# A change to a kernel

A Trainium2 kernel in Tile. Each change is traced through the code before it is run; then its result is given, and at the end why.

## The inputs

From the reference program:

~~~python
D_MODEL = 1024
BATCH = 1
SEQ = 1024
DEPTH = 2
HEAD_DIM = 64
NSA_HEADS = 8
NSA_GROUPS = 2
NSA_HPG = NSA_HEADS // NSA_GROUPS
CMP_BLOCK = 32
CMP_STRIDE = 16
CMP_HIDDEN = 256
SEL_BLOCK = 64
N_SEL = 8
WINDOW = 512
FORCE_BONUS = 1e4
DSA_HEADS = 8
IDX_HEADS = 4
IDX_DIM = 64
DSA_TOPK_MAX = 256
Q_BLOCK = 128
N_BUCKETS = 32
T5_MAX_DIST = 128
N_ATTN_HEADS = NSA_HEADS + DSA_HEADS
LRU_WIDTH = 512
LRU_BLOCKS = 8
LRU_BLOCK_DIM = LRU_WIDTH // LRU_BLOCKS
CONV_WIDTH = 4
LRU_C = 8.0
MLSTM_HEADS = 4
MLSTM_DIM = 128
MLSTM_WIDTH = MLSTM_HEADS * MLSTM_DIM
MLSTM_CHUNK = 64
PLE_DIM = 256
RMS_EPS = 1e-6
NEG = -1e30
N_EVEN = (DEPTH + 1) // 2
N_ODD = DEPTH // 2
NSA_WIDTH = NSA_HEADS * HEAD_DIM
DSA_WIDTH = DSA_HEADS * HEAD_DIM
NSA_KV = NSA_GROUPS * HEAD_DIM
ATTN_SPLITS = (NSA_WIDTH, 6 * NSA_KV, 3 * NSA_HEADS, NSA_WIDTH,
               DSA_WIDTH, HEAD_DIM, HEAD_DIM, IDX_HEADS * IDX_DIM, IDX_DIM, IDX_HEADS, DSA_WIDTH)
ATTN_IN = sum(ATTN_SPLITS)
~~~

The reference program's inputs, by name, type and shape:

~~~text
x: float32 [1, 1024, 1024]
p: float32 [2, 1, 1024, 256]
norm_g: float32 [2, 1024]
final_g: float32 [1024]
ple_w: float32 [2, 256, 1024]
ple_gate_w: float32 [2, 1024, 1024]
t5_table: float32 [32, 16]
attn_w_in: float32 [1, 1024, 3292]
attn_w_out: float32 [1, 1024, 1024]
cmp_pos_k: float32 [1, 32, 64]
cmp_w1_k: float32 [1, 2048, 256]
cmp_w2_k: float32 [1, 256, 64]
cmp_pos_v: float32 [1, 32, 64]
cmp_w1_v: float32 [1, 2048, 256]
cmp_w2_v: float32 [1, 256, 64]
rec_w_in: float32 [1, 1024, 3592]
rec_w_out: float32 [1, 1024, 1024]
lru_conv_w: float32 [1, 4, 512]
lru_conv_b: float32 [1, 512]
lru_wa: float32 [1, 8, 64, 64]
lru_ba: float32 [1, 512]
lru_wx: float32 [1, 8, 64, 64]
lru_bx: float32 [1, 512]
lru_lambda: float32 [1, 512]
mlstm_conv_w: float32 [1, 4, 1024]
mlstm_conv_b: float32 [1, 1024]
mlstm_b_i: float32 [1, 4]
mlstm_b_f: float32 [1, 4]
~~~

## The kernel

This version passes the check below. Parts that the changes do not touch are left out, as marked.

~~~python
import math
from contextlib import ExitStack
import numpy as np
import concourse.bass as bass
import concourse.tile as tile
from concourse import mybir
from concourse._compat import with_exitstack
F32 = mybir.dt.float32
F32R = mybir.dt.float32r
BF = mybir.dt.bfloat16
I32 = mybir.dt.int32
AF = mybir.ActivationFunctionType
OP = mybir.AluOpType
AX = mybir.AxisListType
S = 1024
D = 1024
KT = 8
NT = 8
BIG = 1e30
INF = 3e38
AHEAD, MID = 6, 2
STEPS = (2, 3)
WARM = 14
LOAD, PREP = 1, 5
LB = 5
GAP = 6
FILL = (0, 0, 0, 1)
PT = 6
LATER = (((40, 30), (80, 30)), ((40, 30), (40, 30), (0, 0)))
HOLD = {1: 4, 2: 5}
PRI = 0
TINY = 1.1754943508222875e-38
EPS = 1e-6
C_ID, C_W, C_CM, C_FORCE, C_ANY, C_TRI, C_LAST, C_MLC, C_END = 0, 128, 512, 640, 768, 769, 897, 1025, 1153
def rd(ap):
    return ap.bitcast(F32)
class Pinned:
    def __init__(self, tc, eng):
        self.tc, self.eng = tc, eng
    def __getattr__(self, name):
        def call(*args, **kw):
            return self.tc.keep_in_program_order(getattr(self.eng, name)(*args, **kw))
        return call
@with_exitstack
def trunk_kernel(ctx: ExitStack, tc: tile.TileContext, a, out):
    nc = tc.nc
    T, V, A, G = nc.tensor, nc.vector, nc.scalar, nc.gpsimd
    const = ctx.enter_context(tc.tile_pool(name="const", bufs=1))
    wq = nc.gpsimd
    h1 = ctx.enter_context(tc.tile_pool(name="h1", bufs=8))
    dram = ctx.enter_context(tc.tile_pool(name="dram", bufs=1, space=bass.MemoryType.DRAM))
    def wide(pool, shape, dt=F32, name="wide"):
        return pool.tile(list(shape), dt, name=name, tag="wide")
    def tmp(dt=F32, name="tmp", shape=(128, 512)):
        return tmpp.tile(list(shape), dt, name=name, tag="tmp")
    def mm2(name="mm2"):
        return psum.tile([128, 1024], F32, name=name, tag="mm", bufs=2)
    def mm1(name="mm1"):
        return psum.tile([128, 512], F32, name=name, tag="m1", bufs=3)
    def mmn(name):
        return psum.tile([128, 512], F32, name=name, tag="n1", bufs=1)
    scopes = {}
    def enter(name, **kw):
        scopes[name] = ExitStack()
        return scopes[name].enter_context(tc.tile_pool(name=name, reuse_waits="tile", **kw))
    def leave(*names):
        for n in names:
            scopes.pop(n).close()
# ... lines 69 to 72 left out
    bigp = enter("big", bufs=7)
    wts, stage = enter("wts", bufs=3), 3
    small = enter("small", bufs=1)
    tmpp = enter("tmp0", bufs=5)
    def big(dt=F32, name="big", shape=(128, 1024)):
        return bigp.tile(list(shape), dt, name=name, tag="big")
    def key(dt=F32R, name="key"):
        return l0.tile([128, 1024], dt, name=name, tag="key", bufs=5)
    cst = const.tile([128, 128], F32, name="cst")
    cst0 = l0.tile([128, C_TRI - C_W], F32, name="cst0")
    ident = cst[:, C_ID:C_ID + 128]
    gn = const.tile([128, 3, KT], F32, name="gn")
    ones = const.tile([128, 1], F32, name="ones")
    V.memset(ones, 1.0)
    zero = const.tile([128, 1], F32, name="zero")
    V.memset(zero, 0.0)
    junkc = const.tile([128, 1], F32, name="junkc")
    lo, hi = slice(0, 64), slice(64, 128)
    def split(h, l, src, eng=V):
        A.activation(h, src, AF.Copy)
        eng.tensor_tensor(l, src, rd(h), op=OP.subtract)
    HALF = (slice(0, 512), slice(512, 1024))
    def square_sum(x, acc):
        sq = tmp(name="sq")[:, :x.shape[1]]
        A.activation(sq, x, AF.Square)
        if acc is None:
            return sq
        V.tensor_tensor(sq, acc, sq, OP.add)
        return sq
    def rstd(parts, table):
        ps = mmn("ps_ss")
        n = parts[0].shape[1] // 128
        for t in range(n):
            for j, acc in enumerate(parts):
                T.matmul(ps[:, t:t + 1], acc[:, t * 128:(t + 1) * 128], ones, start=j == 0, stop=j == len(parts) - 1)
        v = small.tile([128, 3, n], F32, name="rs", bufs=2)
        V.tensor_scalar(v[:, 0], ps[:, :n], 1.0 / D, EPS, op0=OP.mult, op1=OP.add)
# ... lines 110 to 116 left out
        for _ in range(1 if table else 3):
# ... lines 118 to 122 left out
    def along(v):
        r = mmn("ps_rs")
        for t in range(v.shape[1]):
            T.matmul(r[:, t * 128:(t + 1) * 128], v[:, t:t + 1].to_broadcast([128, 128]), ident, start=True, stop=True)
        return r
    def halves(pool, name):
        w = [wide(pool, (128, 2, 2, 512), F32R, name) for _ in range(KT // 2)]
        return [(w[k // 2][:, k % 2, 0], w[k // 2][:, k % 2, 1]) for k in range(KT)]
    def scaled(x, g, k, h, l):
        A.activation(h, x, AF.Copy, scale=gn[:, g, k:k + 1])
        V.scalar_tensor_tensor(l, x, gn[:, g, k:k + 1], rd(h), op0=OP.mult, op1=OP.subtract)
    def norms(acc, cols, rows, i, table=False, later=0):
        c = rstd(acc, table)
        V.tensor_copy(cols[:, i * 4:i * 4 + 4], c)
        with tc.high_priority(offset=-later):
            A.activation(rows[:, HALF[i]], along(c), AF.Copy)
    def weights(src, shape, dst=None, space=None):
        a, b = shape
        wh, wl = dst or (wts.tile([128, 1024], F32R, name="wh", tag="wh"),
                         wts.tile([128, 1024], F32R, name="wl", tag="wl"))
        step = max(1, 512 // b)
        for i in range(0, a, step):
            m = min(step, a - i) * b
            w = space or wts.tile([128, 512], F32, name="w", tag="w", bufs=stage)
            wq.dma_start(w[:, :m].rearrange("p (a b) -> p a b", b=b), src[:, i:min(a, i + step)])
            split(wh[:, i * b:i * b + m], wl[:, i * b:i * b + m], w[:, :m], G)
        return [(wh[:, i * b:i * b + b], wl[:, i * b:i * b + b]) for i in range(a)]
    def mm3(ps, wh, wl, xh, xl, first, last):
        T.matmul(ps, wh, xh, start=first, stop=False)
        T.matmul(ps, wh, xl, start=False, stop=False)
        T.matmul(ps, wl, xh, start=False, stop=last)
    def proj(src, X, nk=KT, w=None):
        w = w or weights(src, (nk, 128))
        ps = mm2("ps_proj")
        for c, sl in enumerate(HALF):
            for k in range(nk):
                mm3(ps[:, sl], *w[k], *X[c][k], k == 0, k == nk - 1)
        return ps
    def tokens(X, t, k):
        sl = slice(t % 4 * 128, t % 4 * 128 + 128)
        h, l = X[t // 4][k]
        return h[:, sl], l[:, sl]
    def pair(dt=F32R, n=("kh", "kl")):
        return big(dt, n[0]), big(dt, n[1])
    def times_norm(ps, scale=1.0):
        for sl in HALF:
            t = tmp(name="pn")
            V.scalar_tensor_tensor(t, ps[:, sl], scale, nrow[:, sl], op0=OP.mult, op1=OP.mult)
            yield sl, t
    def stack_q(ps, dst):
        for sl, t in times_norm(ps):
            for e in range(2):
                own, oth = slice(e * 64, e * 64 + 64), slice(64 - e * 64, 128 - e * 64)
                A.activation(dst[e][own, sl], t[own], AF.Copy)
                V.tensor_tensor(dst[e][oth, sl], t[own], rd(dst[e][own, sl]), OP.subtract)
    def stack_k(t, own, kh, kl):
        oth = slice(64 - own.start, 128 - own.start)
        A.activation(kh[own], t[own], AF.Copy)
        A.activation(kh[oth], t[own], AF.Copy)
        V.tensor_tensor(kl[own], t[own], rd(kh[own]), OP.subtract)
        V.tensor_tensor(kl[oth], t[own], rd(kh[own]), OP.subtract)
    def stack_hl(t, own, k):
        oth = slice(64 - own.start, 128 - own.start)
        A.activation(k[own], t[own], AF.Copy)
        V.tensor_tensor(k[oth], t[own], rd(k[own]), OP.subtract)
    nc.gpsimd.dma_start(gn, a["gn"])
    nc.gpsimd.dma_start(cst, a["cst"][:, :C_W])
    nc.gpsimd.dma_start(cst0, a["cst"][:, C_W:C_TRI])
    wbx = xp.tile([128, 4224], F32R, name="wbx", tag="x")
    wb = []
    ncol = const.tile([128, NT], F32, name="ncol")
    nrow = const.tile([128, S], F32, name="nrow")
    A.activation(ncol[:, :1], zero, AF.Sqrt)
    X = [halves(h1, "x0") for _ in range(2)]
    xin, win = [], []
    def load_x(i, k):
        x = key(F32, "x") if len(xin) < 5 else big(name="x")
        xin.append(x.rearrange("p (a b) -> p a b", a=2))
        nc.sync.dma_start(xin[-1], a["x"][k:k + 2, :, HALF[i]].rearrange("k p s -> p k s"))
    def load_wb(w, n):
        w = w[:, :n * 348].rearrange("p (a b) -> p a b", a=n)
        nc.sync.dma_start(w, a["wb"][:, len(win):len(win) + n, :])
        win.extend(w[:, j] for j in range(n))
    load_x(0, 0)
    for j in range(2):
        load_wb(wts.tile([128, 512], F32, name="w", tag="w", bufs=stage), 1)
    load_x(0, 2)
    load_wb(small.tile([128, 1024], F32, name="wb", tag="bt"), 2)
    load_x(0, 4)
    load_wb(big(name="wb"), 2)
    load_x(0, 6)
    load_wb(big(name="wb"), 2)
    for k in range(0, KT, 2):
        load_x(1, k)
    idle = rel.tile([128, 512], BF, name="idle", tag="relu")
    V.memset(idle, 0.0)
    ps = mmn("ps_idle")
    for _ in range(WARM):
        T.matmul(ps, idle[:, :128], idle, start=True, stop=True)
    PV, PA = Pinned(tc, V), Pinned(tc, A)
    part = lambda i, k: xin[4 * i + k // 2][:, k % 2]
    def scale_tile(i, k):
        h, l = X[i][k]
        PA.activation(h, part(i, k), AF.Copy, scale=gn[:, 0, k:k + 1])
        PV.scalar_tensor_tensor(l, part(i, k), gn[:, 0, k:k + 1], rd(h), op0=OP.mult, op1=OP.subtract)
    def square(i, k, acc):
        sq = tmp(name="sq")
        PA.activation(sq, part(i, k), AF.Square)
        if acc is not None:
            PV.tensor_tensor(sq, acc, sq, OP.add)
        return sq
    for k in range(KT):
        b = wbx[:, k * 696:k * 696 + 696] if k < 6 else big(F32R, "wb")
        wb.append((b[:, :348], b[:, 348:696]))
        PA.activation(wb[k][0], win[k], AF.Copy)
        G.tensor_tensor(wb[k][1], win[k], rd(wb[k][0]), op=OP.subtract)
        scale_tile(0, k)
    acc = None
    for k in range(KT):
        acc = square(0, k, acc)
        scale_tile(1, k)
    norms([acc], ncol, nrow, 0, True)
    acc = None
    for k in range(KT):
        acc = square(1, k, acc)
    norms([acc], ncol, nrow, 1, True)
    tok = l0.tile([128, NT, 348], F32, name="tok")
    gate, wi = tok[:, :, 320:344], tok[:, :, 344:]
    banks = [m[:, sl] for m in (mm2("ps_tok"), mm2("ps_tok")) for sl in HALF] + [mm1("ps_tok") for _ in range(3)]
    for t in range(NT):
        ps = banks[t] if t < 7 else mm2("ps_tok")
        for k in range(KT):
            mm3(ps[:, :348], *tokens(X, t, k), *wb[k], k == 0, k == KT - 1)
        A.activation(tok[:, t], ps[:, :348], AF.Copy, scale=ncol[:, t:t + 1])
    A.activation(gate, gate, AF.Sigmoid)
    A.activation(junkc, gate[:, NT - 1, :1], AF.Exp)
    V.tensor_scalar(wi, wi, 0.0625, None, op0=OP.mult)
    sm = small.tile([128, 288], F32, name="sm")
    nc.sync.dma_start(sm, a["sm"])
    pos, w2 = sm[:, :32].rearrange("p (a b) -> p a b", a=2), sm[:, 32:288].rearrange("p (a b c) -> p a b c", a=2, b=2)
    t5 = tmp(name="t5", shape=(96, 32))
    nc.sync.dma_start(t5, a["t5"])
    tb = small.tile([96, 16], F32, name="tb")
    tbb = small.tile([97, 16], BF, name="tbb")
    tbp = small.tile([96, 16], BF, name="tbp")
    ohb = small.tile([97, 2, 383], BF, name="ohb", tag="bt")
    nc.gpsimd.dma_start(ohb, a["oh"])
    V.memset(tbb[96:97], BIG)
    V.tensor_tensor(tb, t5[:, 16:], t5[:, :16], OP.subtract)
    for c in range(3):
        V.tensor_copy(tbp, tb)
        V.tensor_copy(tbb[c * 32:c * 32 + 32], tbp[c * 32:c * 32 + 32])
        V.tensor_tensor(tb, tb, tbp, OP.subtract)
    bd = dram.tile([16, 128, 385], F32, name="bd")
    bd1 = dram.tile([16, 384], F32, name="bd1")
    ps = mm1("ps_b")
    T.matmul(ps[:16, :383], tbb, ohb[:, 1], start=True, stop=True)
    brow = tmp(name="brow", shape=(16, 384))
    A.activation(brow[:, :383], ps[:16, :383], AF.Copy)
    nc.sync.dma_start(bd1[:, :383], brow[:, :383])
    for g in range(0, 16, 4):
        nc.scalar.dma_start(bd[g:g + 4, :, :383].rearrange("h p c -> p h c"),
                          bd1[g:g + 4, :383].unsqueeze(0).to_broadcast([128, 4, 383]))
    biasc = l0.tile([128, 8, 120], F32, name="biasc")
    G.memset(biasc[:, :, :48], 0.0)
    G.memset(biasc[:, :, 63:], BIG)
    ps = mm1("ps_bc")
    for i in range(15):
        c = i - 8
        T.matmul(ps[:, i * 16:(i + 1) * 16], ohb[:, 0, 96 - 16 * c:224 - 16 * c], tbb, start=True, stop=True)
    A.activation(biasc[:, :, 48:63], ps[:, :240].rearrange("p (j h) -> p h j", h=16)[:, :8], AF.Copy)
    qi = []
    for c in range(2):
        q2 = pair(n=("qi", "qi"))
        stack_q(proj(a["wa"][c], X), q2)
        qi += q2
    ps = proj(a["wa"][2], X)
    ki, kb = pair(), key()
    for sl, t in times_norm(ps):
        stack_k(t, lo, ki[0][:, sl], ki[1][:, sl])
        stack_hl(t, hi, kb[:, sl])
    def fetched(c):
        wh, wl = (wts.tile([128, 1024], F32R, name=n, tag=n) for n in ("wh", "wl"))
        parts = []
        for i in range(2):
            sl = slice(i * 512, i * 512 + 512)
            w = wts.tile([128, 512], F32, name="w", tag="w", bufs=stage)
            wq.dma_start(w.rearrange("p (a b) -> p a b", b=128), a["wa"][c][:, i * 4:i * 4 + 4])
            def part(w=w, sl=sl):
                PA.activation(wh[:, sl], w, AF.Copy)
                G.tensor_tensor(wl[:, sl], w, rd(wh[:, sl]), op=OP.subtract)
            parts.append(part)
        return [(wh[:, k * 128:k * 128 + 128], wl[:, k * 128:k * 128 + 128]) for k in range(KT)], parts
    chunks = list(range(7, 23)) + [3, 4, 6, 5]
    got = [fetched(chunks[0]), fetched(chunks[1])]
    ready = [f for _, parts in got for f in parts]
    xall = xp.tile([128, 4224], F32, name="xall", tag="x")
    mall = l0.tile([128, 4224], BF, name="mall")
    xs, ms = {}, {}
    POOL = ()
    for t in range(2, NT):
        n = 128 * (t + 1)
        xs[t] = xall[:, 64 * t * (t + 1) - 384:64 * t * (t + 1) - 384 + n]
        ms[t] = mall[:, 64 * t * (t + 1) - 384:64 * t * (t + 1) - 384 + n]
        for h in range(4):
            for c in range(0, n, 512):
                m = min(512, n - c)
                ps = mm1("ps_idx")
                for i in range(2):
                    T.matmul(ps[:, :m], qi[h][:, t * 128:(t + 1) * 128], ki[i][:, c:c + m], start=i == 0, stop=i == 1)
                x = xs[t][:, c:c + m]
                e = V
                r = rel.tile([128, 512], F32, name="relu", tag="relu")
                PA.activation(r[:, :m], ps[:, :m], AF.Relu)
                if h == 0:
                    e.tensor_scalar(x, r[:, :m], wi[:, t, 0:1], None, op0=OP.mult)
                else:
                    e.scalar_tensor_tensor(x, r[:, :m], wi[:, t, h:h + 1], x, op0=OP.mult, op1=OP.add)
        if ready:
            ready.pop(0)()
        V.tensor_tensor(xs[t][:, n - 128:], xs[t][:, n - 128:], cst0[:, C_CM - C_W:C_CM - C_W + 128], OP.add)
    qd = dram.tile([4, NT, 64, 2, 4, 128], F32, name="qd")
    zd = dram.tile([8, 128, S], F32, name="zd")
    ks, kw = [key(), key()], [key(), key()]
    def keys_of_groups(t, dst, sl):
        stack_hl(t, lo, dst[0][:, sl])
        stack_hl(t, hi, dst[1][:, sl])
    ACT_T = (2, 5, 7)
    thr = const.tile([128, 6], F32, name="thr")
    for t in range(2, NT):
        V.memset(thr[:, t - 2:t - 1], 128 * (t + 1) - (511.5 if t in ACT_T else 255.5))
    cnt = const.tile([128, 6], F32, name="cnt")
    pre = const.tile([128, 6], I32, name="pre")
    cand = const.tile([128, 6], I32, name="cand")
    ncand = const.tile([128, 6], F32, name="ncand")
    keep = const.tile([128, 6], I32, name="keep")
    kth = const.tile([128, 6], F32, name="kth")
    junk = xp.tile([128, 1024], BF, name="junk")
    junka = xp.tile([128, 1024], mybir.dt.int8, name="junka")
    bigc = const.tile([128, 1], F32, name="bigc")
    V.memset(bigc, BIG)
    def count(x, thresh, op, dst):
        PV.tensor_scalar(junk[:, :x.shape[1]], x, thresh, None, op0=op, op1=OP.add, accum_out=dst)
    def search_step(bit, fill):
        PV.tensor_scalar(cand, pre, 1 << bit, None, op0=OP.bitwise_xor)
        for t in range(2, NT):
            j = slice(t - 2, t - 1)
            c = cand[:, j].bitcast(F32)
            if t in ACT_T:
                PA.activation(junka[:, :128 * (t + 1)], xs[t], AF.Sign, bias=c, scale=-1.0, accum_out=cnt[:, j])
            else:
                count(xs[t], c, OP.is_lt, cnt[:, j])
        for f in fill:
            f()
        PV.tensor_tensor(keep, cnt, thr, OP.is_le)
        PV.copy_predicated(pre, keep, cand)
    def search_end():
        PV.tensor_scalar(ncand, pre.bitcast(F32), -1.0, None, op0=OP.mult)
        PV.tensor_tensor(kth, pre.bitcast(F32), ncand, OP.max)
        PV.tensor_scalar(kth, kth, TINY, None, op0=OP.is_ge)
        PV.tensor_tensor(kth, kth, pre.bitcast(F32), OP.mult)
    def choose(t):
        j = slice(t - 2, t - 1)
        n = 128 * (t + 1)
        w = big(name="tk")
        PV.tensor_scalar(w[:, :n], xs[t], kth[:, j], INF, op0=OP.is_lt, op1=OP.mult)
        PV.tensor_tensor_reduce(w[:, :n], w[:, :n], xs[t], 1.0, INF, OP.add, OP.min, kth[:, j])
        count(xs[t], kth[:, j], OP.is_gt, cnt[:, j])
        PV.tensor_scalar(cnt[:, j], cnt[:, j], -1.0, 256.0, op0=OP.mult, op1=OP.add)
        PV.tensor_scalar(junk[:, :n], xs[t], kth[:, j], None, op0=OP.is_equal)
        rank = w
        PV.tensor_tensor_scan(rank[:, :n], junk[:, :n], zero.to_broadcast([128, n]), 0.0, op0=OP.add, op1=OP.max)
        PV.scalar_tensor_tensor(rank[:, :n], rank[:, :n], cnt[:, j], junk[:, :n], op0=OP.is_le, op1=OP.mult)
        PV.scalar_tensor_tensor(xs[t], xs[t], kth[:, j], rank[:, :n], op0=OP.is_gt, op1=OP.add)
        A.activation(ms[t], xs[t], AF.Identity, bias=bigc, scale=-BIG)
    def store_q(c, q2, t0, n):
        for i in range(2):
            for e in range(2):
                nc.sync.dma_start(qd[c // 2, t0:t0 + n, :, i, (c % 2) * 2 + e, :].rearrange("t d q -> d t q"),
                                  rd(q2[i][e * 64:e * 64 + 64, :n * 128]).rearrange("d (t q) -> d t q", t=n))
    def half_proj(ps, w, i, out):
        for k in range(KT):
            mm3(ps, *w[k], *X[i][k], k == 0, k == KT - 1)
        V.tensor_tensor(out, ps, nrow[:, HALF[i]], OP.mult)
    def q_done(c, t):
        q2 = pair(n=("qst", "qst"))
        PA.activation(q2[0], t, AF.Copy)
        G.tensor_tensor(q2[1], t, rd(q2[0]), op=OP.subtract)
        store_q(c, q2, 0, NT)
    def z_done(c, t):
        PA.activation(t, t, AF.Silu)
        nc.sync.dma_start(zd[c], t)
    for t in range(2, NT):
        count(xs[t], 0.0, OP.is_ge, cnt[:, t - 2:t - 1])
    PV.tensor_scalar(pre, cnt, 255.5, -1.0, op0=OP.is_lt, op1=OP.mult)
    bits = list(range(30, -1, -1))
    ends = [[2], [7], [6], [5], [4, 3]]
    todo = []
    for n, c in enumerate(chunks[:16]):
        ps = proj(None, X, w=got[n][0])
        if n + 2 < len(chunks):
            got.append(fetched(chunks[n + 2]))
            todo += got[-1][1]
        m = min(len(bits), STEPS[n % len(STEPS)])
        for i in range(m):
            k = -(-len(todo) // (m - i))
            search_step(bits.pop(0), todo[:k])
            todo = todo[k:]
        for f in todo:
            f()
        if not bits:
            if m:
                search_end()
# ... lines 436 to 438 left out
        if c < 15:
            PV.scalar_tensor_tensor(t, ps, -0.125, nrow, op0=OP.mult, op1=OP.mult)
            todo = [lambda c=c, t=t: q_done(c - 7, t)]
        else:
            PV.tensor_tensor(t, ps, nrow, OP.mult)
            todo = [lambda c=c, t=t: z_done(c - 15, t)]
    for f in todo:
        f()
    blk = [[], []]
    def blocks_of(w, ps):
        src = []
        for g in range(2):
            own = slice(g * 64, g * 64 + 64)
            k2 = big(name="kc2")
            V.tensor_tensor(k2[lo], ps[own], nrow[own], OP.mult)
            A.activation(k2[hi, :1023], k2[lo, 1:], AF.Copy)
            src.append(k2)
        for q in range(2):
            bt = big(name="blk")
            b = bt.rearrange("p (l g c) -> p l g c", l=8, g=2)
            V.memset(b[:, :, :, 63:], 0.0)
            for g in range(2):
                k2 = src[g][:]
                win = bass.AP(tensor=k2.tensor, offset=k2.offset + q * 16, ap=[k2.ap[0], [2, 8], [16, 63]])
                V.tensor_tensor(b[:, :, g, :63], win,
                                pos[:, w, q * 8:q * 8 + 8].unsqueeze(2).to_broadcast([128, 8, 63]), OP.add)
            blk[w].append(bt)
    kcs = l0.tile([128, 128], F32R, name="kcs")
    vc2 = l0.tile([128, 2, 128], F32, name="vc2")
    G.memset(vc2[lo, :, 64:], 0.0)
    G.memset(vc2[hi, :, :64], 0.0)
    def compress(w):
        ps = mm1("ps_hid")
        for q in range(4):
            w1 = big(name="w1", shape=(128, 4, 256))
            nc.sync.dma_start(w1, a["w1"][w][:, q * 4:q * 4 + 4, :])
            for i in range(4):
                j = q * 4 + i
                T.matmul(ps[:, :256], blk[w][j // 8][:, (j % 8) * 128:(j % 8) * 128 + 128], w1[:, i],
                         start=j == 0, stop=j == 15)
        hid = tmp(name="hid", shape=(128, 256))
        A.activation(hid, ps[:, :256], AF.Tanh, scale=0.5)
        V.scalar_tensor_tensor(hid, hid, 1.0, ps[:, :256], op0=OP.add, op1=OP.mult)
        pt = mm1("ps_hidt")
        for c in range(2):
            T.transpose(pt[:, c * 128:(c + 1) * 128], hid[:, c * 128:(c + 1) * 128], ident)
        hidt = tmp(name="hidt", shape=(128, 2, 128))
        A.activation(hidt.rearrange("p a b -> p (a b)"), pt[:, :256], AF.Copy, scale=0.5)
        ps = mm1("ps_cmp")
        if w == 0:
            for c in range(2):
                T.matmul(ps[:64, :128], w2[:, 0, c, :], hidt[:, c, :], start=c == 0, stop=c == 1)
            stack_hl(ps[:, :128], lo, kcs)
        else:
            for c in range(2):
                T.matmul(ps[:, :64], hidt[:, c, :], w2[:, 1, c, :], start=c == 0, stop=c == 1)
            for g in range(2):
                A.activation(vc2[lo, g, :64], ps[g * 64:g * 64 + 64, :64], AF.Copy)
                A.activation(vc2[hi, g, 64:], ps[g * 64:g * 64 + 64, :64], AF.Copy)
    def first_keys(w, dst):
        ps, t = mm2("ps_kw")[:, :512], small.tile([128, 512], F32, name="kwp", tag="bt")
        half_proj(ps, w, 0, t)
        keys_of_groups(t, dst, HALF[0])
    def prefetch(c):
        w, parts = fetched(c)
        for f in parts:
            f()
        return w
    ps = proj(None, X, w=got[16][0])
    wkw = prefetch(6)
    for t in ends[0]:
        choose(t)
    blocks_of(0, ps)
    ps = proj(None, X, w=got[17][0])
    wks = prefetch(5)
    compress(0)
    blocks_of(1, ps)
    first_keys(wkw, kw)
    compress(1)
    first_keys(wks, ks)
    leave("tmp0", "small", "wts", "big", "rel", "xp", "ps0")
    small = enter("att", bufs=2)
    wts, stage = enter("wfirst", bufs=1, side="right"), 1
    def pieces(src, space=None):
        w = []
        for i in (0, 4):
            v = wts.tile([128, 2, 512], F32R, name="wf", tag="wf", bufs=2)
            w += weights(src[:, i:i + 4], (4, 128), (v[:, 0], v[:, 1]), space if i else None)
        return w
    psum = enter("ps1", bufs=1, space=bass.MemoryType.PSUM)
    wm = cst0[:, :384]
    def scores(t, g, h, q, keys, k0, far, near, scale, vi):
        n = 128 * (t + 1) - k0
        nf = max(0, 128 * (t - 1) - k0)
        L = small.tile([128, 1024], F32, name="L", bufs=LB)
        st = small.tile([128, 4], F32, name="st", bufs=8)
        prev = INF
        k = 0
        cut = [0, n] if n <= 512 else [0, min(512, nf), n]
        for c, m in zip(cut, np.diff(cut).tolist()):
            s = psum.tile([128, 512], F32, name="ps_s", tag="s", bufs=3)
# ... lines 540 to 559 left out
    def transposed(L, t, k0):
        nk = t + 1 - k0 // 128
        ps = []
        for b in range(0, nk, 4):
            m = min(4, nk - b)
            pt = psum.tile([128, 512], F32, name="ps_pt", tag="pt", bufs=3)
            for i in range(m):
                T.transpose(pt[:, i * 128:(i + 1) * 128], L[:, (b + i) * 128:(b + i + 1) * 128], ident)
            p = small.tile([128, 512], F32, name="pt", bufs=PT)
            A.activation(p[:, :m * 128], pt[:, :m * 128], AF.Copy)
            ps += [p[:, i * 128:(i + 1) * 128] for i in range(m)]
        return ps
    def weighted(pair, O, last):
        nk = len(pair[0][0])
        for i in range(nk):
            for ps, d in pair:
                h, vi = d["h"], d["vi"]
                c = h // 2 + (2 if vi == 4 else 0)
                T.matmul(O[(h % 2) * 64:(h % 2) * 64 + 64, c * 128:c * 128 + 128],
                         tok[:, d["k0"] // 128 + i, vi * 64:vi * 64 + 64], ps[i],
                         start=False, stop=last and i == nk - 1, skip_group_check=True)
    def compressed(g, t, q):
        s = psum.tile([128, 512], F32, name="ps_c", tag="c", bufs=1)
# ... lines 583 to 586 left out
        pc = small.tile([128, 4, 64], F32, name="pc")
        st = small.tile([128, 4, 4], F32, name="stc")
# ... lines 589 to 591 left out
        V.tensor_reduce(st[:, 0], pc, AX.X, OP.min)
        G.tensor_tensor(pc, pc, bc(st[:, 0]), op=OP.subtract)
        A.activation(pc, pc, AF.Exp, scale=-1.0)
        if t >= 4:
# ... lines 596 to 605 left out
        else:
            V.tensor_tensor(pc, pc, bc(st[:, 2]), OP.mult)
            V.scalar_tensor_tensor(pc, pc, TINY, pc, op0=OP.is_ge, op1=OP.mult)
            w = small.tile([128, 160], F32, name="imp")
# ... lines 610 to 619 left out
        pt = psum.tile([128, 512], F32, name="ps_ct", tag="c", bufs=1)
        for i in range(2):
            T.transpose(pt[:, i * 128:(i + 1) * 128], pc[:, 2 * i:2 * i + 2].rearrange("p h c -> p (h c)"), ident)
        p = small.tile([128, 256], F32, name="pct", bufs=1)
        A.activation(p, pt[:, :256], AF.Copy)
        return p, sel
    class Block:
        pass
    bias = {}
    def load(p, t):
        u = Block()
        u.t, u.p, u.q = t, p, {}
        for g in (p, 2 + p):
            u.q[g] = small.tile([128, 2, 4, 128], F32R, name="q", bufs=4)
            for e in range(2):
                nc.sync.dma_start(rd(u.q[g][e * 64:e * 64 + 64]), qd[g, t])
            if g not in bias:
                bias[g] = small.tile([128, 4, 256], F32, name="bias", bufs=4)
                nc.sync.dma_start(bias[g], bass.AP(tensor=bd.tensor, offset=bd.offset + g * 4 * 128 * 385 + 127,
                                                     ap=[[384, 128], [128 * 385, 4], [1, 256]]))
        u.z = small.tile([128, 4, 128], F32, name="z")
# ... lines 641 to 643 left out
    def prepare(u):
# ... lines 645 to 649 left out
        same = lambda v: v
        u.cmp, sel = compressed(g, t, u.q[g])
        k0 = max(0, t - 4) * 128
        w0 = 0 if t >= 4 else 128
        win, chosen, dsa = [], [], []
        for h in range(4):
            mul = lambda b: gate[:, t, (g * 4 + h) * 3 + b:(g * 4 + h) * 3 + b + 1]
            near = bias[g][:, h, 256 - nn:]
            win.append(dict(g=g, h=h, keys=kw[g], k0=k0, near=near, scale=mul(2), vi=2 + g,
                            far=lambda x, y: (wm[:, w0 + x:w0 + y], same)))
            def sel_mask(near=near):
                nm = small.tile([128, 256], F32, name="nm", bufs=3)
                G.tensor_tensor(blocks(nm[:]), blocks(near),
                                sel[:, nf // 64:n // 64].unsqueeze(2).to_broadcast([128, 4, 64]), op=OP.add)
                return nm
            if sel is None:
                more = dict(near=near, far=lambda x, y: (zero.to_broadcast([128, y - x]), same))
            else:
                more = dict(near=sel_mask, far=lambda x, y: (
                    sel[:, x // 64:y // 64].unsqueeze(2).to_broadcast([128, (y - x) // 64, 64]), blocks))
            chosen.append(dict(g=g, h=h, keys=ks[g], k0=0, scale=mul(1), vi=g, **more))
            near = bias[2 + g][:, h, 256 - nn:]
            def top_mask(near=near):
                nm = small.tile([128, 256], F32, name="nm", bufs=3)
                G.tensor_tensor(nm, near, ms[t][:, nf:n], op=OP.add)
                return nm
            dsa.append(dict(g=2 + g, h=h, keys=kb, k0=0, near=top_mask if t >= 2 else near, scale=None, vi=4,
                            far=lambda x, y: (ms[t][:, x:y], same)))
        u.heads = win[:2] + dsa[:2] + win[2:] + dsa[2:] + chosen
        for d in u.heads:
            d["t"], d["q"] = t, u.q[d["g"]]
    def begin(u):
        u.O = psum.tile([128, 512], F32, name="ps_o", tag="o", bufs=1)
        T.matmul(u.O[:, :256], vc2[:, u.p], u.cmp, start=True, stop=False, skip_group_check=True)
    Y = [{}, {}]
    def finish(u):
        c, p = u.t // 4, u.p
        sl = slice(u.t % 4 * 128, u.t % 4 * 128 + 128)
        y = small.tile([128, 4, 128], F32, name="y")
        V.tensor_tensor(y, u.O.rearrange("p (a b) -> p a b", a=4), u.z, OP.mult)
        for i, k in enumerate((2 * p, 4 + 2 * p)):
            if k not in Y[c]:
                Y[c][k] = wide(h1, (128, 2, 2, 512), F32R, "y")
            h, l = Y[c][k][:, :, 0, sl], Y[c][k][:, :, 1, sl]
            A.activation(h, y[:, 2 * i:2 * i + 2], AF.Copy)
            G.tensor_tensor(l, y[:, 2 * i:2 * i + 2], rd(h), op=OP.subtract)
    def attention():
        fw = pieces(a["wa"][6], small.tile([128, 512], F32, name="fill", bufs=1))
        order = [(p, t) for t in range(NT) for p in range(2)]
        with tc.high_priority(offset=1000):
            blocks = [load(*order[0])]
        prepare(blocks[0])
        units = [(u, k) for u in range(len(order)) for k in range(12)]
        pend = {}
        def projections():
            w = fw
            todo = [(kw, 6, 1), (ks, 5, 1)]
            for n, (kind, c, i) in enumerate(todo):
                ps = psum.tile([128, 512], F32, name="ps_fill", tag="pt", bufs=3)
                t = small.tile([128, 512], F32, name="fill", bufs=1)
# ... lines 710 to 715 left out
                for _ in range(GAP):
                    yield
                w = pieces(a["wa"][todo[n + 1][1]] if n + 1 < len(todo) else a["wo"][0, 0])
                for _ in range(GAP):
                    yield
            nonlocal_w.append(w)
        nonlocal_w = []
        fill = projections()
        def mask(j):
            if j < len(units):
                i, k = units[j]
                d = blocks[i].heads[k]
                if callable(d["near"]):
                    d["near"] = d["near"]()
        mask(0)
        mask(1)
        for j in range(len(units) + AHEAD):
            for _ in range(FILL[min(j, len(FILL) - 1)]):
                next(fill, None)
            if j < len(units):
                i, k = units[j]
                mask(j + 2)
                pend[j] = scores(**blocks[i].heads[k])
                if k == LOAD and i + 1 < len(order):
                    blocks.append(load(*order[i + 1]))
                if k == PREP and i + 1 < len(order):
                    prepare(blocks[i + 1])
            b = j - AHEAD + MID
            if 0 <= b < len(units):
                i, k = units[b]
                d = blocks[i].heads[k]
# ... lines 747 to 757 left out
        return nonlocal_w[0]
    wq = nc.sync
    first = attention()
    leave("ps1", "att", "l0")
    h2 = ctx.enter_context(tc.tile_pool(name="h2", bufs=8, reuse_waits="tile"))
    Y = [[(Y[c][k // 2 * 2][:, k % 2, 0], Y[c][k // 2 * 2][:, k % 2, 1]) for k in range(KT)] for c in range(2)]
    def sub_layer_end(l, Y, xin, consume, first=None):
        x1 = [halves(h2, "x1") for c in range(2)]
        for c in range(KT):
            ps = proj(a["wo"][l, c], Y, w=first if c == 0 else None)
            for i, sl in enumerate(HALF):
                xr = tmp(name="xr")
# ... lines 770 to 772 left out
        pe = ple.tile([128, 2, 2, 2, 512], F32R, name="pe")
        P = [[(pe[:, c, k, 0], pe[:, c, k, 1]) for k in range(2)] for c in range(2)]
# ... lines 775 to 782 left out
        def gated(c, ps, pp, i, lo, n, acc, last=False):
            x = xo[c][:, i * 512 + lo:i * 512 + lo + n]
            h, l = (rd(v[:, lo:lo + n]) for v in x1[i][c])
            if last:
                s = tmp(name="sg")[:, :n]
# ... lines 788 to 796 left out
            return square_sum(x, acc)
        def embed(pp, w, i, sl=slice(0, 512)):
            for k in range(2):
                mm3(pp, *w[k], *(x[:, sl] for x in P[i][k]), k == 0, k == 1)
        def gate_sum(ps, w, i, sl=slice(0, 512)):
            for k in range(KT):
                mm3(ps, *w[k], *(x[:, sl] for x in x1[i][k]), k == 0, k == KT - 1)
        def embed_weights(c):
            v = ple.tile([128, 2, 256], F32R, name="wple", bufs=2)
            return weights(a["plew"][l, c], (2, 128), (v[:, 0], v[:, 1]))
        held = {}
        def hold(c):
            dst = None
            if c < 6:
                v = wide(h1, (128, 2, 1024), F32R, "wg")
                dst = v[:, 0], v[:, 1]
            v = ple.tile([128, 2, 256], F32R, name="wheld", bufs=4)
            held[c] = weights(a["plew"][l, c], (2, 128), (v[:, 0], v[:, 1])), weights(a["gatew"][l, c], (KT, 128), dst)
        def both_weights(c):
            return embed_weights(c), weights(a["gatew"][l, c], (KT, 128))
        ahead = [both_weights(0)]
        for c in range(4):
            if c < 3:
                ahead.append(both_weights(c + 1))
            if c in HOLD:
                hold(HOLD[c])
# ... lines 823 to 829 left out
        for c in range(4, 8):
            if c not in held:
                hold(c)
        for i, lo, n in ((0, 0, 512), (1, 0, 512)) if l == 0 else ((0, 0, 512), (1, 0, 256), (1, 256, 256)):
            acc, sl = accs[i][:, lo:lo + n], slice(lo, lo + n)
            for c in (4, 5, 6, 7) if i == 0 else (6, 7, 4, 5):
                t, pp = mm2("ps_gate"), mm1("ps_ple")
                gate_sum(t[:, :n], held[c][1], i, sl)
                embed(pp[:, :n], held[c][0], i, sl)
                acc = gated(c, t[:, :n], pp[:, :n], i, lo, n, acc, c == 5 and lo > 0)
            with tc.high_priority(offset=-LATER[l][i + lo // 256][0]):
                consume(i, lo, n, xo, xpair, acc if lo else [acc])
    xd = dram.tile([KT, 128, S], F32, name="xd")
    X = []
    def next_layer(i, lo, n, x, xpair, acc):
        X.append(halves(h2, "x1n"))
        for c in range(KT):
            nc.sync.dma_start(xd[c, :, HALF[i]], x[c][:, HALF[i]])
            scaled(x[c][:, HALF[i]], 1, c, *X[i][c])
        norms(acc, ncol, nrow, i, later=LATER[0][i][1])
    wts, stage = enter("wts", bufs=2), 2
    psum = enter("ps2", bufs=1, space=bass.MemoryType.PSUM)
    tmpp = enter("tmp1", bufs=6)
# ... lines 853 to 859 left out
    vx = l1.tile([128, NT, 4, 129], F32, name="vx")
    G.memset(vx[:, :, :, 128:], 1.0)
    lif = l1.tile([128, NT, 8], F32, name="lif")
# ... lines 863 to 869 left out
    for half in range(2):
        for grp in range(2):
            n = 264 - 8 * grp
            for t in range(half * 4, half * 4 + 4):
# ... lines 874 to 876 left out
                A.activation(vx[:, t, 2 - 2 * grp:4 - 2 * grp, :128], ps[:, :256].rearrange("p (h e) -> p h e", h=2),
                             AF.Copy, scale=ncol[:, t:t + 1])
                if grp == 0:
                    V.tensor_scalar(lif[:, t], ps[:, 256:264], ncol[:, t:t + 1], None, op0=OP.mult)
    cst1 = l1.tile([128, C_END - C_TRI], F32, name="cst1")
    nc.sync.dma_start(cst1, a["cst"][:, C_TRI:])
    vec = l1.tile([128, 3, 4], F32, name="vec")
    nc.sync.dma_start(vec, a["vecs"])
    cw = l1.tile([128, 12, 5], F32, name="cw")
    nc.sync.dma_start(cw[:, :4], a["convc"])
    nc.sync.dma_start(cw[:, 4:], a["convd"])
    bif = l1.tile([128, 8], F32, name="bif")
# ... lines 889 to 904 left out
    QK = 0.25 * 128 ** -0.5
    N32 = NT * 4
    lf = l1.tile([128, NT, 4], F32, name="lf")
    li = l1.tile([128, NT, 4], F32, name="li")
# ... lines 909 to 919 left out
    for sl in HALF:
        row.append(tmp(name="row"))
        A.activation(row[-1][:4], pr[0][:4, sl], AF.Copy)
        V.tensor_tensor_scan(row[-1][:4], row[-1][:4], pr[1][:4, sl], row[0][:4, 511:] if len(row) > 1 else 0.0,
                             op0=OP.add, op1=OP.max)
    bm = l1.tile([128, 2, N32], F32, name="bm")
    ps = mm1("ps_bm")
    T.matmul(ps[:, :N32], cst1[:, C_TRI - C_TRI:C_TRI - C_TRI + 128], flat(lf), start=True, stop=True)
    V.tensor_copy(bm[:, 0], ps[:, :N32])
    ps = mm1("ps_m")
# ... lines 930 to 932 left out
    ps = mm1("ps_last")
    T.matmul(ps[:, :2 * N32], cst1[:, C_LAST - C_TRI:C_LAST - C_TRI + 128], flat(bm), start=True, stop=True)
    lastv = l1.tile([128, 2, N32], F32, name="lastv")
    V.tensor_copy(flat(lastv), ps[:, :2 * N32])
    b_, m_, bl_, ml_ = bm[:, 0], bm[:, 1], lastv[:, 0], lastv[:, 1]
    gt = l1.tile([128, 6, N32], F32, name="gt")
    PREV, U, AS, WK, KEEP, EMN = range(6)
    mp = l1.tile([128, N32], F32, name="mp")
    V.memset(mp[:, :4], 0.0)
    V.tensor_copy(mp[:, 4:], ml_[:, :N32 - 4])
    V.tensor_tensor(gt[:, U], b_, m_, OP.subtract)
    V.tensor_tensor(gt[:, PREV], gt[:, U], mp, OP.add)
    V.tensor_tensor(gt[:, AS], flat(li), b_, OP.subtract)
    V.tensor_tensor(gt[:, WK], bl_, ml_, OP.subtract)
    V.tensor_tensor(gt[:, KEEP], gt[:, WK], mp, OP.add)
    V.tensor_tensor(gt[:, WK], gt[:, WK], gt[:, AS], OP.add)
# ... lines 949 to 953 left out
    def rec(dt=F32, name="rec"):
        return rgp.tile([128, 512], dt, name=name, tag="rec", bufs=4)
    def conv(ps, c, half, x):
        w = tmp(name="cin", shape=(128, 515))
        if half:
            V.tensor_tensor(w, ps[:, 509:], nrow[:, 509:], OP.mult)
        else:
            V.memset(w[:, :3], 0.0)
            V.tensor_tensor(w[:, 3:], ps[:, :512], nrow[:, :512], OP.mult)
        A.activation(x, w[:, 3:], AF.Identity, bias=cw[:, c, 4:5], scale=cw[:, c, 3:4])
        for i in range(3):
            V.scalar_tensor_tensor(x, w[:, i:i + 512], cw[:, c, i:i + 1], x, op0=OP.mult, op1=OP.add)
        return x
    s8 = softplus_of_minus(vec[:, 2], l1.tile([128, 5, 4], F32, name="spl"))
    V.tensor_scalar(s8, s8, -8.0, None, op0=OP.mult)
    V.tensor_scalar(vec[:, 1], vec[:, 1], 0.5, None, op0=OP.mult)
    v = rgp.tile([128, 2, 1024], F32R, name="gws")
# ... lines 971 to 976 left out
    for c in range(4):
        ps = proj(a["ra"][c], X)
        late = []
        for half, sl in enumerate(HALF):
# ... lines 981 to 983 left out
            if half == 0:
                ahead = proj(a["ra"][4 + c], X)
            pg = [mm1("ps_g"), mm1("ps_g")]
            for i in range(2):
                mm3(pg[i], *gws[i * 4 + c], xh, xl, True, True)
            A.activation(r[:, sl], pg[0], AF.Sigmoid, bias=vec[:, 0, c:c + 1])
            late.append(pg[1])
        for half, sl in enumerate(HALF):
            A.activation(ig[:, sl], late[half], AF.Tanh, scale=0.5, bias=vec[:, 1, c:c + 1])
            V.scalar_tensor_tensor(x[:, sl], ig[:, sl], 1.0, x[:, sl], op0=OP.add, op1=OP.mult)
        h = hs[c]
        A.activation(ig, r, AF.Tanh, scale=s8[:, c:c + 1])
        A.activation(r, r, AF.Exp, scale=s8[:, c:c + 1])
        A.activation(h, r, AF.Square)
        V.scalar_tensor_tensor(h, h, 1.0, ig, op0=OP.add, op1=OP.mult)
        A.activation(h, h, AF.Sqrt, scale=-0.25)
        V.tensor_tensor(x, x, h, OP.mult)
        V.tensor_tensor_scan(h, r, x, 0.0, op0=OP.mult, op1=OP.add)
        v = wide(h1, (128, 2, S), F32, "qk")
        for i in range(2):
            ps = proj(a["ra"][8 + c], X) if i else ahead
            for half, sl in enumerate(HALF):
                y = conv(ps, 4 + 4 * i + c, half, tmp(name="conv"))
# ... lines 1007 to 1010 left out
    C = l1.tile([128, 4, 129], F32, name="C")
    ht = [wide(h1, (128, 2, S), F32, "ht") for _ in range(2)]
    ht = [ht[c // 2][:, c % 2] for c in range(4)]
    for t in range(NT):
        sl = slice(t * 128, (t + 1) * 128)
        col = lambda k, h: gt[:, k, t * 4 + h:t * 4 + h + 1]
        h4 = lambda x: x.rearrange("p (h e) -> p h e", h=4)
# ... lines 1018 to 1020 left out
        e = small.tile([128, 512], F32, name="e", tag="e")
# ... lines 1022 to 1027 left out
        V.scalar_tensor_tensor(e, pS, QK, e, op0=OP.mult, op1=OP.mult)
        num = small.tile([128, 4, 129], F32, name="num")
        for p in range(2):
            if t:
                pi = mm1("ps_i")
                for h in (2 * p, 2 * p + 1):
                    o = pi[:, (h % 2) * 256:(h % 2) * 256 + 129]
                    T.matmul(o, qk[h][:, sl], C[:, h], start=True, stop=True)
                    A.activation(num[:, h], o, AF.Copy, scale=col(PREV, h))
            pn = mm1("ps_n")
            for h in (2 * p, 2 * p + 1):
# ... lines 1039 to 1046 left out
        d = small.tile([128, 2, 4], F32, name="den")
# ... lines 1048 to 1054 left out
        for h in range(4):
            T.transpose(pt[:, h * 128:(h + 1) * 128], num[:, h, :128], ident)
            A.activation(ht[h][:, sl], pt[:, h * 128:(h + 1) * 128], AF.Copy)
        if t < NT - 1:
            pk = mm1("ps_k")
            for h in range(4):
                T.transpose(pk[:, h * 128:(h + 1) * 128], qk[4 + h][:, sl], ident)
            kw_ = small.tile([128, 512], F32, name="kw", tag="e")
# ... lines 1063 to 1074 left out
    Y = [[], []]
    for p in range(4):
# ... lines 1077 to 1080 left out
        for c in (2 * (p % 2), 2 * (p % 2) + 1):
            if p >= 2:
                ps = proj(a["ra"][16 + c], X)
                for sl, g in times_norm(ps):
                    A.activation(g, g, AF.Tanh, scale=0.5)
# ... lines 1086 to 1096 left out
        sl = slice(i * 512 + lo, i * 512 + lo + n)
# ... lines 1098 to 1101 left out
        with tc.high_priority(offset=-LATER[1][i + lo // 256][1]):
# ... lines 1103 to 1118 left out
_NAMES = ["x", "p", "gn", "cst", "oh", "sm", "t5", "wa", "wb", "w1", "wo", "plew", "gatew",
# ... lines 1120 to 1145 left out
def _layout(i):
    o = {}
    tiles = lambda w: w.reshape(-1, 128, w.shape[-1])
    chunks = lambda w: np.ascontiguousarray(
        w.reshape(w.shape[0] // 128, 128, w.shape[1] // 128, 128).transpose(2, 1, 0, 3))
# ... lines 1151 to 1160 left out
    wb = np.concatenate([cols(896, 128), cols(1152, 128), cols(2392, 64), cols(1280, 24), cols(2776, 4)], 1)
    o["wb"] = tiles(wb).transpose(1, 0, 2)
# ... lines 1163 to 1167 left out
    o["t5"] = np.concatenate([np.tile(i["t5_table"], (3, 1)), np.tile(i["t5_table"][31], (96, 1))], 1)
# ... lines 1169 to 1184 left out
def kernel(**inputs):
# ... lines 1186 to 1189 left out
    for name, arr in _layout({k: np.asarray(v) for k, v in inputs.items()}).items():
        arrays[f"in_{name}_dram"] = arr
        aps[name] = nc.dram_tensor(f"in_{name}_dram", arr.shape, mybir.dt.from_np(arr.dtype), kind="ExternalInput").ap()
    out = nc.dram_tensor("out_0_dram", (KT, 128, S), F32, kind="ExternalOutput").ap()
# ... lines 1194 to 1196 left out
    got = np.asarray(r.results[0]["out_0_dram"])
    return np.ascontiguousarray(got.reshape(D, S).T)[None]
~~~

## The check

Each version is built for the chip and then run in the instruction-level simulator with its race detector on. The run must end, and the outputs must be finite and agree with the reference within bounds. A version can fail by a data race, a semaphore race, a deadlock, NaN or inf, wrong values, a read of memory that it has not written, or a refusal by the build. The simulator fills memory that was never written with NaN and refuses most reads of bytes that still belong to an earlier tile. Tile gives a tile its slot at its first write; tiles of one tag take their slots in the order in which the code first writes them, while other ready work may be reordered; a deadlock over slots is found when the kernel is built. The race detector takes semaphore waits and drains, with what follows from them, as order. Queue order serves between TensorE's matmuls and transposes, except in the row-tile case below; on another engine it does not order a compute instruction's write after an earlier compute instruction's read, whatever the distance. It also counts as data races, when nothing orders them, two engines on one PSUM bank and 32-partition quadrant, reads included; two matmuls from different row tiles of one tiling mode into one bank and quadrant; and two Pool instructions in which different Q7 cores both read or both write the same 16 partitions, the cores being counted from each operand's start partition. A wait on an engine's compute instruction covers its earlier compute instructions. Most reads of SBUF or PSUM bytes last written under another tensor's name are refused, padding included.

## Change 1, to the kernel above

~~~diff
--- before.py
+++ after.py
@@ -219,7 +219,7 @@
     ps = mmn("ps_idle")
     for _ in range(WARM):
         T.matmul(ps, idle[:, :128], idle, start=True, stop=True)
-    PV, PA = Pinned(tc, V), Pinned(tc, A)
+    PV, PA, PG = Pinned(tc, V), Pinned(tc, A), Pinned(tc, G)
     part = lambda i, k: xin[4 * i + k // 2][:, k % 2]
     def scale_tile(i, k):
         h, l = X[i][k]
@@ -235,7 +235,7 @@
         b = wbx[:, k * 696:k * 696 + 696] if k < 6 else big(F32R, "wb")
         wb.append((b[:, :348], b[:, 348:696]))
         PA.activation(wb[k][0], win[k], AF.Copy)
-        G.tensor_tensor(wb[k][1], win[k], rd(wb[k][0]), op=OP.subtract)
+        PG.tensor_tensor(wb[k][1], win[k], rd(wb[k][0]), op=OP.subtract)
         scale_tile(0, k)
     acc = None
     for k in range(KT):
@@ -246,6 +246,24 @@
     for k in range(KT):
         acc = square(1, k, acc)
     norms([acc], ncol, nrow, 1, True)
+    def fetched(c):
+        wh, wl = (wts.tile([128, 1024], F32R, name=n, tag=n) for n in ("wh", "wl"))
+        parts = []
+        for i in range(2):
+            sl = slice(i * 512, i * 512 + 512)
+            w = wts.tile([128, 512], F32, name="w", tag="w", bufs=stage)
+            PG.dma_start(w.rearrange("p (a b) -> p a b", b=128), a["wa"][c][:, i * 4:i * 4 + 4])
+            def part(w=w, sl=sl):
+                PA.activation(wh[:, sl], w, AF.Copy)
+                PG.tensor_tensor(wl[:, sl], w, rd(wh[:, sl]), op=OP.subtract)
+            parts.append(part)
+        return [(wh[:, k * 128:k * 128 + 128], wl[:, k * 128:k * 128 + 128]) for k in range(KT)], parts
+    def prefetch(c):
+        w, parts = fetched(c)
+        for f in parts:
+            f()
+        return w
+    wi3 = [prefetch(c) for c in range(3)]
     tok = l0.tile([128, NT, 348], F32, name="tok")
     gate, wi = tok[:, :, 320:344], tok[:, :, 344:]
     banks = [m[:, sl] for m in (mm2("ps_tok"), mm2("ps_tok")) for sl in HALF] + [mm1("ps_tok") for _ in range(3)]
@@ -294,28 +312,16 @@
     qi = []
     for c in range(2):
         q2 = pair(n=("qi", "qi"))
-        stack_q(proj(a["wa"][c], X), q2)
+        stack_q(proj(None, X, w=wi3[c]), q2)
         qi += q2
-    ps = proj(a["wa"][2], X)
+    ps = proj(None, X, w=wi3[2])
     ki, kb = pair(), key()
     for sl, t in times_norm(ps):
         stack_k(t, lo, ki[0][:, sl], ki[1][:, sl])
         stack_hl(t, hi, kb[:, sl])
-    def fetched(c):
-        wh, wl = (wts.tile([128, 1024], F32R, name=n, tag=n) for n in ("wh", "wl"))
-        parts = []
-        for i in range(2):
-            sl = slice(i * 512, i * 512 + 512)
-            w = wts.tile([128, 512], F32, name="w", tag="w", bufs=stage)
-            wq.dma_start(w.rearrange("p (a b) -> p a b", b=128), a["wa"][c][:, i * 4:i * 4 + 4])
-            def part(w=w, sl=sl):
-                PA.activation(wh[:, sl], w, AF.Copy)
-                G.tensor_tensor(wl[:, sl], w, rd(wh[:, sl]), op=OP.subtract)
-            parts.append(part)
-        return [(wh[:, k * 128:k * 128 + 128], wl[:, k * 128:k * 128 + 128]) for k in range(KT)], parts
     chunks = list(range(7, 23)) + [3, 4, 6, 5]
-    got = [fetched(chunks[0]), fetched(chunks[1])]
-    ready = [f for _, parts in got for f in parts]
+    got = [fetched(chunks[0])]
+    ready = got[0][1][:]
     xall = xp.tile([128, 4224], F32, name="xall", tag="x")
     mall = l0.tile([128, 4224], BF, name="mall")
     xs, ms = {}, {}
@@ -340,6 +346,9 @@
                     e.scalar_tensor_tensor(x, r[:, :m], wi[:, t, h:h + 1], x, op0=OP.mult, op1=OP.add)
         if ready:
             ready.pop(0)()
+            if not ready and len(got) == 1:
+                got.append(fetched(chunks[1]))
+                ready = got[1][1][:]
         V.tensor_tensor(xs[t][:, n - 128:], xs[t][:, n - 128:], cst0[:, C_CM - C_W:C_CM - C_W + 128], OP.add)
     qd = dram.tile([4, NT, 64, 2, 4, 128], F32, name="qd")
     zd = dram.tile([8, 128, S], F32, name="zd")
@@ -499,11 +508,6 @@
         ps, t = mm2("ps_kw")[:, :512], small.tile([128, 512], F32, name="kwp", tag="bt")
         half_proj(ps, w, 0, t)
         keys_of_groups(t, dst, HALF[0])
-    def prefetch(c):
-        w, parts = fetched(c)
-        for f in parts:
-            f()
-        return w
     ps = proj(None, X, w=got[16][0])
     wkw = prefetch(6)
     for t in ends[0]:
~~~

### Trace

**1. The diff, in order.**
- `PG = Pinned(tc, G)` is a third pinned proxy, for Pool.
- The eight `wb[k][1]` subtractions move from `G` to `PG`; same operands.
- `fetched` and `prefetch` move up to just after the second `norms`. Their DMAs go from `wq` to `PG.dma_start`, and their subtraction from `G` to `PG`. Tags touched: `wh`, `wl`, `w` (3 slots each, `stage` = 3).
- `wi3` prefetches `wa` chunks 0, 1 and 2 before the token projections.
- `stack_q(proj(None, X, w=wi3[c]), q2)` and `proj(None, X, w=wi3[2])` replace the `weights` calls.
- `got` starts with chunk 7 only. Chunk 8 is fetched inside the index loop once `ready` is empty.
- The late `prefetch` definition is removed.

**2. Names.** Does the inner `def part` break `part = lambda i, k: xin[...]`, which `scale_tile` and `square` call? The inner one is local to `fetched`, so the lambda stays as it was. At the new position `fetched` reads `wts`, `stage`, `PA`, `PG` and `a`; all are bound, `wts, stage = enter("wts", bufs=3), 3` among them. `wi3` does not touch `wi`, which is unpacked from `tok` a line or two later. The late callers `prefetch(6)` and `prefetch(5)` find the moved function. `wq` is still `nc.gpsimd` throughout this phase, so the issuing queue is unchanged.

**3. Operands of `proj(None, X, w=...)`.** `w = w or weights(src, (nk, 128))`: each `wi3[c]` is a list of eight pairs, so it is truthy and `None` is never indexed. The old path with `step` = 4 wrote `wh[:, 0:512]` and `wh[:, 512:1024]`. The two parts now write those same ranges from `a["wa"][c][:, 0:4]` and `[:, 4:8]`. Pair k is columns k·128 to k·128+128 on both paths. The high part is an ACT Copy into F32R and the low part is w minus `rd(wh)`, as in `split`. Values match, and every column is written before the matmuls read it.

**4. Staging slots, tag `w`, three.** The order of first writes is: L0, L1 (the two `load_wb` tiles), 0a, 0b, 1a, 1b, 2a, 2b, 7a, 7b, 8a, 8b, 9a, 9b. Could a pinned Pool DMA wait for a slot whose release sits behind it on the same pinned stream?
- 0a takes the third slot, free.
- 0b needs L0 released. Its readers are `PA.activation(wb[0][0], ...)` and the `PG` subtraction for k = 0, both earlier.
- 1a needs L1, read by the k = 1 pair, earlier.
- 1b needs 0a, whose part ran in `prefetch(0)` before `fetched(1)`.
- 2a needs 0b and 2b needs 1a: both earlier.
- 7a needs 1b and 7b needs 2a: both consumed inside the prefetches.
- 8a needs 2b, done. 8b needs 7a, whose part must precede it; step 5 checks that.

**5. The index loop by hand.** `ready` begins as [7a, 7b].
- t = 2: 7a's part runs; one remains.
- t = 3: 7b's part runs; `ready` is empty and `len(got) == 1`, so 8a and 8b are issued and `ready` becomes two parts.
- t = 4: 8a's part.
- t = 5: 8b's part; `ready` is empty but `len(got)` is 2, so nothing further.
- t = 6, 7: the outer `if ready` is false.

8b therefore follows 7a's part in pinned order, and the cycle suspected in step 4 does not exist. The old form issued four DMAs ahead of any part, where the fourth needed the first's release. With pinning that would have put a DMA ahead of its own release, but this form issues only two at a time. `ready = got[0][1][:]` is a copy, so the pops do not alter `got`.

**6. Main loop.** At n = 0, `got` has two entries, so `got.append(fetched(chunks[2]))` is entry 2, as `got[n][0]` expects. 9a needs 7b and 9b needs 8a, both consumed. The slices `todo[:k]` and the closing `for f in todo: f()` run both weight parts in `todo` before the next n, so at most two DMAs are outstanding. In a middle trip, n = 7, the two DMAs of entry 9 need slots whose parts ran at n = 5 and n = 6. The last trip, n = 15, fetches entry 17, and its parts run in that trip. Lines 436 to 438 are left out; `todo` is drained in a printed line above them. Then `prefetch(6)` and `prefetch(5)` each issue two DMAs and run two parts, the same pattern.

**7. Slots of `wh` and `wl`, three each.** The sequence is 0, 1, 2, 7, 8, 9, 10. Chunks 0 to 2 fill the three slots at once and are held until their projections. Does anything between need a fourth? No `weights` call remains before the index loop; `wb` lies in `wbx` and `big`. Chunk 7's first write is at t = 2, behind `ps_idx` relus that need `qi` and `ki`, hence `proj` of 0, 1 and 2. Those matmuls do not depend on chunk 7, so slot 0 frees. Chunk 8 takes chunk 1's slot, chunk 9 takes chunk 2's. Chunk 10's parts come after `proj` of entry 0, which read the slot it reuses.

**8. Pinned ACT against pinned Pool.** ACT runs: the `wb` copies and scales, squares, `wh` copies of 0 to 2, then relus. Pool runs: the `wb` subtractions, then DMA, DMA, subtraction, subtraction per chunk. A `wh` copy needs its DMA, which needs only earlier work. A `wl` subtraction needs the `wh` copy, whose ACT predecessors are squares that wait for `xin` and `tmp` slots, freed by `PV` and by `rstd` (partly left out). None of those waits on a later Pool instruction. The cross edges all point forward in program order.

**9. Does pinning remove a semaphore?** A DMA's completion is not given by queue order: the Trainium skill's DMA page says even same-queue DMAs are unordered and that only the full completion count shows the data landed. Pinning adds an order of issue; the reader `PA.activation(wh[:, sl], w, AF.Copy)` still has its tracked dependency on the `w` bytes. The reuse DMA likewise keeps its write-after-read wait on ACT and on Pool.

**10. Pool rules and space.** All `PG` compute is SBUF to SBUF, on partitions 0 to 127 for every operand, so each Q7 core keeps its own 16 partitions, and no PSUM is touched. No tile shape or `bufs` grew, so no sum is needed. Whether `keep_in_program_order` accepts a DMA's returned instruction is not shown in the printed code; no line refuses it, and it remains the one unproved call.

**11. Weighing.** No fault was found. The riskiest new access is the pinned DMA into 8b's staging slot; `if not ready and len(got) == 1` closes it by placing that DMA after 7a's and 7b's parts. Wrong values are closed by the identical column layout, and slot cycles by the counts above. The remaining doubt is pinning a DMA. The forecast is that the version passes.

Verdict before the run: it passes the check (chance of passing: 86 in 100).

### Result

The version passed the check. It also gave the right result on a Trainium2 chip.

## Why change 1 passed

A near version deadlocked:

~~~text
DeadlockException: Deadlock detected!
Tile w_784 (needed by I-785, InstDMACopy from kernel.py::42) is waiting for a slot of tag 'w' (without tag= or offset=, a tile's tag is its name) of pool 'wts' (bufs=3); all of that tag's slots are held by w_776, w_778, w_782.
Tile ps_idx_962 (needed by I-963, InstMatmult from kernel.py::338) is waiting for a slot of tag 'm1' of pool 'ps0' (bufs=3); all of that tag's slots are held by ps_idx_944, ps_idx_950, ps_idx_956.
If the tiles on a line above must be live at the same time, raise bufs= for their tag or give some of them another tag.
  line 1195, in kernel: with tile.TileContext(nc) as tc:
~~~

From that version to this one:

~~~diff
--- before.py
+++ after.py
@@ -321,6 +321,6 @@
         stack_hl(t, hi, kb[:, sl])
     chunks = list(range(7, 23)) + [3, 4, 6, 5]
-    got = [fetched(chunks[0]), fetched(chunks[1])]
-    ready = [f for _, parts in got for f in parts]
+    got = [fetched(chunks[0])]
+    ready = got[0][1][:]
     xall = xp.tile([128, 4224], F32, name="xall", tag="x")
     mall = l0.tile([128, 4224], BF, name="mall")
@@ -347,4 +347,7 @@
         if ready:
             ready.pop(0)()
+            if not ready and len(got) == 1:
+                got.append(fetched(chunks[1]))
+                ready = got[1][1][:]
         V.tensor_tensor(xs[t][:, n - 128:], xs[t][:, n - 128:], cst0[:, C_CM - C_W:C_CM - C_W + 128], OP.add)
     qd = dram.tile([4, NT, 64, 2, 4, 128], F32, name="qd")
~~~

The easiest break is the pinned Pool order against the three slots of tag `w`. `fetched` issues two `PG.dma_start`, and a stage tile is released only after `PG.tensor_tensor(wl[:, sl], w, ...)` in its part. First writes run L0, L1, then two per chunk for 0, 1, 2, 7, 8, so chunk 8's second tile takes the slot of chunk 7's first.

The near version wrote `got = [fetched(chunks[0]), fetched(chunks[1])]`: four pinned DMAs ahead of any of their parts. The fourth waited for a release whose Pool subtraction was pinned behind that same DMA. The message fits: `w_784`, needed by I-785, a DMA copy, waits while `w_776`, `w_778` and `w_782` hold all three slots. They are likely chunk 7's two tiles and chunk 8's first. The `ps_idx_962` line is likely a consequence: chunk 8's second `PA.activation` never gets its data, and the pinned relus behind it stop freeing `m1` banks.

Here `got = [fetched(chunks[0])]`, and `if not ready and len(got) == 1:` issues chunk 8 only after both chunk 7 parts, at t = 3. In the kernel before the change the four fetches also stood together, but `wq.dma_start` and `G.tensor_tensor` were unpinned, so Pool work could be reordered. The slot rule comes from the message; the pinned order comes from the code.

The trace in hindsight. Steps 4 and 5 decided it: step 4 raised a pinned DMA waiting for its own later release, and step 5 ran t = 2 to 7 and found 8b behind 7a's part. Step 5 also described the near version's fault, four DMAs with the fourth needing the first's release, before its message was shown. Step 10's open doubt, whether `keep_in_program_order` accepts a DMA, is settled by the build and run. Step 8 leaned on the partly left-out `rstd`, and step 6 passed over the left-out lines after `search_end()`; the pass shows no deadlock there. The chip run, separately, gave the right result.

To carry over. When both the DMAs that fill a rotating stage tag and the reads that free it are pinned on one engine, count the fills issued before the first freeing read: with `bufs=3` and all slots drained, a fourth fill ahead of that read deadlocks the build.
